# A change to a kernel

A Trainium2 kernel in Tile. Each change is traced through the code before it is run; then its result is given, and at the end why.

## The inputs

From the reference program:

~~~python
D_MODEL = 1024
BATCH = 1
SEQ = 1024
DEPTH = 1
GRID_W = 64
CTX_LEN = 256
A_HEADS = 4
A_DK = 128
A_DV = 128
A_KW = A_HEADS * A_DK
A_VW = A_HEADS * A_DV
A_CHUNK = 16
B_WIDTH = 1024
B_HEADDIM = 64
B_HEADS = B_WIDTH // B_HEADDIM
B_GROUPS = 4
B_HPG = B_HEADS // B_GROUPS
B_STATE = 128
B_CONV = 5
B_CONV_CH = B_WIDTH + 2 * B_GROUPS * B_STATE
B_CHUNK = 128
IN_SIZES = (A_KW, A_KW, A_KW, A_VW, A_VW, B_WIDTH, B_CONV_CH, B_HEADS, B_HEADS, D_MODEL, D_MODEL)
IN_COLS = sum(IN_SIZES)
IN_SPLITS = tuple(int(s) for s in np.cumsum(IN_SIZES)[:-1])
DN_ALPHA = (2 * DEPTH) ** 0.25
DN_BETA = (8 * DEPTH) ** -0.25
LN_EPS = 1e-5
RMS_EPS = 1e-6
F_FLOOR = 1e-30
kernel_name = "hybrid_hgrn2_ssd_prefix_dit"
_first_inputs = setup_inputs
_narrow_inputs = setup_inputs
~~~

The reference program's inputs, by name, type and shape:

~~~text
x: float32 [1, 1024, 1024]
c: float32 [1, 1024]
ctx: float32 [1, 256, 1024]
c_ctx: float32 [1024]
w_mod: float32 [1, 1024, 3072]
b_mod: float32 [1, 3072]
w_in: float32 [1, 1024, 7712]
a_lb_logits: float32 [2, 1, 512]
a_norm_w: float32 [1, 128]
b_conv_w: float32 [1, 5, 2048]
b_conv_b: float32 [1, 2048]
b_dt_bias: float32 [1, 2, 16]
b_a_log: float32 [1, 2, 16]
b_d: float32 [1, 16]
b_norm_w: float32 [1, 1024]
w_proj_a: float32 [1, 512, 1024]
w_proj_b: float32 [1, 1024, 1024]
w_out: float32 [1, 1024, 1024]
ln_g: float32 [1, 1024]
ln_b: float32 [1, 1024]
~~~

## The kernel

This version passes the check below. Parts that the changes do not touch are left out, as marked.

~~~python
from collections import deque
from itertools import chain, islice
import numpy as np
import concourse.bass as bass
from concourse import mybir
P = 128
HP = P // 2
D = 1024
KT = D // P
L = 1024
LC = 256
NT = L // P
NTC = LC // P
NTA = NT + NTC
ROW = 64
DN_ALPHA = 2.0 ** 0.25
LN_EPS = 1e-5
RMS_EPS = 1e-6
F_FLOOR = 1e-30
AH = 4
BH = 16
BG = 4
HPG = 4
O_Q, O_FF, O_FB, O_I, O_G, O_Z, O_X, O_DT, O_GA, O_GB = (
    0, 512, 1024, 1536, 2048, 2560, 3584, 5632, 5664, 6688)
LEVELS = (1, 2, 4, 8, 16, 32, 64)
AHEAD = 600
GRAIN = 512
FILL_T, FILL_A, FILL_B, FILL_L = 0.8, 0.8, 1.1, 1.2
OUT1, OUT2 = 1, 4
GATES = (1, 1, 1, 4)
F32 = mybir.dt.float32
F32R = mybir.dt.float32r
U8 = mybir.dt.uint8
AF = mybir.ActivationFunctionType
ALU = mybir.AluOpType
PSUM = bass.MemoryType.PSUM
DRAM = bass.MemoryType.DRAM
C_ID, C_LE, C_GE, C_ONE, C_SEL, C_TOT = 0, 128, 256, 384, 512, 576
def constants():
    r = np.arange(P)
    cols = [np.eye(P), r[:, None] <= r[None, :], r[:, None] >= r[None, :], np.ones((P, P)),
            np.tile(np.eye(2, 32).reshape(1, -1), (P, 1))]
    x = (r[:, None] % HP) ^ r[None, :HP]
    masks = [(x >= h) & (x < 2 * h) for h in LEVELS[:-1]]
    return (np.concatenate([np.asarray(a, np.float32) for a in cols], axis=1),
            np.concatenate(masks, axis=1).astype(np.float32))
def sub(t, base, dims):
    return bass.AP(t.tensor, t.offset + base, [list(t.ap[0])] + [list(d) for d in dims])
class Fill:
    def __init__(self):
        self.q = deque()
    def add(self, gen, name):
        self.q.append((name, gen))
    def step(self):
        while self.q:
            try:
                return next(self.q[0][1])
            except StopIteration:
                self.q.popleft()
        return None
    def until(self, name):
        while any(n == name for n, _ in self.q):
            self.step()
    def window(self, scan, rate):
        due = 0.0
        for w in scan:
            due += w * rate
            while due > 0:
                done = self.step()
                if done is None:
                    break
                due -= done
def hybrid(tc, x, c, ctx, c_ctx, w_mod, b_mod, w_in, lb_logits, a_norm_w, conv_w, conv_b, dt_bias,
# ... lines 75 to 77 left out
    V, S, T, G = nc.vector, nc.scalar, nc.tensor, nc.gpsimd
# ... lines 79 to 82 left out
    def pool(st, name, bufs=1, **kw):
        return st.enter_context(tc.tile_pool(name=name, bufs=bufs, **kw))
    with root:
# ... lines 86 to 88 left out
        dp = pool(root, "dram", space=DRAM)
        hp = pool(root, "h")
        def pj(name):
            return ps.tile([P, 512], F32, tag="pj", bufs=3, name=name)
        def sc(name):
            return ps.tile([P, 512], F32, tag="sc", bufs=5, name=name)
        def h4(name, dtype=F32, shape=(P, L)):
            return hp.tile(list(shape), dtype, tag="h4", bufs=20, name=name)
        first = [0]
        def ahead(n=AHEAD):
            return tc.high_priority(offset=max(0, min(n, tc.cur_priority - first[0])))
        cst = cp.tile([P, C_TOT], F32, name="cst")
# ... lines 101 to 103 left out
        m_le = cst[:, C_LE:C_LE + P]
        m_ge = cst[:, C_GE:C_GE + P]
        ones = cst[:, C_ONE:C_ONE + P]
        sel = lambda i: cst[:, C_SEL + i * 32:C_SEL + (i + 1) * 32]
        epsr = cp.tile([P, 1], F32, name="epsr")
        V.memset(epsr, RMS_EPS)
        epsl = cp.tile([P, 1], F32, name="epsl")
        V.memset(epsl, LN_EPS)
        ya_d = dp.tile([AH * P, L], F32, name="ya_d")
        yb_d = dp.tile([D, L], F32, name="yb_d")
        ga_d = dp.tile([D, L], F32, name="ga_d")
        gb_d = dp.tile([D, L], F32, name="gb_d")
        cum_d = dp.tile([2, BH, L], F32, name="cum_d")
        ecum_d = dp.tile([2, BH, L], F32, name="ecum_d")
        def split(raw, hi, lo):
            S.copy(hi, raw)
            V.tensor_tensor(lo, raw, hi, ALU.subtract)
        def load_w(src, kn, n, name, n_ahead=AHEAD):
            with ahead(n_ahead):
                raw = wp.tile([P, kn, n], F32, tag="wr", name=name + "r")
                hi = wp.tile([P, kn, n], F32R, tag="wh", name=name + "h")
                lo = wp.tile([P, kn, n], F32R, tag="wl", name=name + "l")
                nc.sync.dma_start(raw, src)
                split(raw, hi, lo)
            return hi, lo
        def mm3(dst, pairs, first=True, last=True):
            n = len(pairs)
            for i, ((ah, al), (bh, bl)) in enumerate(pairs):
                T.matmul(dst, ah, bh, start=(first and i == 0), stop=False)
                T.matmul(dst, al, bh, start=False, stop=False)
                T.matmul(dst, ah, bl, start=False, stop=(last and i == n - 1))
# ... lines 135 to 139 left out
        def hsl(k, t0, n):
            if t0 < L:
                return hh[k][:, t0:t0 + n], hl[k][:, t0:t0 + n]
            return hc[k // 4][:, k % 4, :], hc[2 + k // 4][:, k % 4, :]
        def w_col(col, name, n_ahead=AHEAD):
            return load_w(w_in3[:, :, col:col + P], KT, P, name, n_ahead)
        def proj(col, parts, name, w=None):
            hi, lo = w or w_col(col, name)
            for t0, n in parts:
                acc = pj(f"{name}_{t0}")
                mm3(acc[:, :n], [((hi[:, k, :], lo[:, k, :]), hsl(k, t0, n)) for k in range(KT)])
                yield t0, n, acc[:, :n]
        def proj_k(col, parts, name):
            hi, lo = w_col(col, name)
            accs = [pj(f"{name}_{t0}") for t0, n in parts]
            for k in range(KT):
                for (t0, n), acc in zip(parts, accs):
                    mm3(acc[:, :n], [((hi[:, k, :], lo[:, k, :]), hsl(k, t0, n))], first=(k == 0), last=(k == KT - 1))
            for (t0, n), acc in zip(parts, accs):
                yield t0, n, acc[:, :n]
        with ExitStack() as st:
            sp = pool(st, "stage")
            rv = lambda a, n: a.rearrange("(r p) -> r p", p=P)
            rowc = sp.tile([32, P], F32, name="rowc")
# ... lines 164 to 166 left out
            bd8 = sp.tile([8, 2], F32, name="bd8")
            G.dma_start(bd8, b_d[0].rearrange("(j i) -> j i", i=2))
            nrow = 33
            rows = sp.tile([P, P], F32, name="rows")
# ... lines 171 to 176 left out
            rows2 = sp.tile([P, P], F32, name="rows2")
            G.dma_start(rows2[:80, :], conv_w[0].rearrange("t (b p) -> (t b) p", p=P))
            bdr = sp.tile([8, 2, 64], F32, name="bdr")
            wms, xs = {}, {}
            def load_mod(k):
                for q_ in range(2):
                    w = sp.tile([P, 4, 2, P], F32, tag="wm", bufs=8, name=f"wm{k}_{q_}")
                    for s_ in range(2):
                        nc.sync.dma_start(w[:, :, s_, :], w_mod3[:, 4 * q_:4 * q_ + 4, s_, k * P:(k + 1) * P])
                    wms[k, q_] = w
            def load_x(src, i, n):
                for j in range(n):
                    xt = sp.tile([P, D], F32, name=f"xt{i + j}")
                    r = (i + j) % NT
                    nc.sync.dma_start(xt, src[r * P:(r + 1) * P, :])
                    xs[i + j] = xt
# ... lines 193 to 200 left out
            cact = cp.tile([P, 16], F32, name="cact")
            sg = sp.tile([P, 16], F32, name="sg")
# ... lines 203 to 206 left out
            c32 = sp.tile([P, KT, 32], F32, name="c32")
            V.memset(c32, 0.0)
            V.tensor_copy(c32[:, :, 0:2], cact[:].rearrange("p (a k) -> p k a", a=2))
            bm = cp.tile([P, 16], F32, name="bm")
            V.tensor_copy(bm[:, :8], tc_[:, 16:24])
            V.tensor_scalar(bm[:, 8:], tc_[:, 24:32], 1.0, None, ALU.add)
            par = cp.tile([P, 160], F32, name="par")
# ... lines 214 to 221 left out
            modc = cp.tile([P, 2, KT, 2], F32, name="modc")
            mods = {}
            def mod_mm(k):
                mods[k] = acc = sc(f"mod{k}")
                for q_ in range(2):
                    for kd in range(4):
                        T.matmul(acc[32 * kd:32 * kd + 32, :256].rearrange("p (a b) -> p a b", a=2),
                                 c32[:, 4 * q_ + kd, :], wms[k, q_][:, kd, :, :], start=(q_ == 0), stop=(q_ == 1))
            def mod_col(k):
                mrow = sp.tile([P, 256], F32, tag="mrow", bufs=2, name=f"mrow{k}")
                S.copy(mrow, mods[k][:, :256])
                tm = sc(f"tm{k}")
                for s_ in range(2):
                    T.transpose(tm[:, s_ * P:(s_ + 1) * P], mrow[:, s_ * P:(s_ + 1) * P], ident)
                ms = sp.tile([P, 2, 2], F32, tag="ms", bufs=2, name=f"ms{k}")
                V.tensor_reduce(ms, sub(tm[:], 0, [[P, 2], [1, 2], [32, 4]]), mybir.AxisListType.X, ALU.add)
                V.tensor_tensor(modc[:, :, k, :], ms, bm[:, k:16:8].unsqueeze(2).broadcast_to([P, 2, 2]), ALU.add)
            def h_part(k, t0, n):
                w = 0 if t0 < L else 1
                tx = sc(f"tx{t0}_{k}")
                for i in range(n // P):
                    T.transpose(tx[:, i * P:(i + 1) * P], xs[t0 // P + i][:, k * P:(k + 1) * P], ident)
                hm = sp.tile([P, 512], F32, tag="hm", bufs=3, name=f"hm{t0}_{k}")
                hi, lo = hsl(k, t0, n)
                scale, shift = modc[:, 1, k, w:w + 1], modc[:, 0, k, w:w + 1]
                S.activation(hi, tx[:, :n], AF.Identity, scale=scale, bias=shift)
                V.tensor_scalar(hm[:, :n], tx[:, :n], scale, shift, ALU.mult, ALU.add)
                (G if t0 else V).tensor_tensor(lo, hm[:, :n], hi, ALU.subtract)
            def d_part(k, t0):
                for d, wd_ in ((0, w_ff), (1, w_fb)):
                    mm3(accs[d, t0], [((wd_[0][:, k, :], wd_[1][:, k, :]), hsl(k, t0, 512))],
                        first=(k == 0), last=(k == KT - 1))
            lbc = cp.tile([P, 8], F32, name="lbc")
            oml = cp.tile([P, 8], F32, name="oml")
            def params():
# ... lines 257 to 263 left out
                sm = sp.tile([P, 8], F32, name="sm")
                mx = sp.tile([P, 8], F32, name="mx")
# ... lines 266 to 274 left out
            LATE = 3
# ... lines 276 to 297 left out
        tst = ExitStack()
        tp_ = pool(tst, "steps")
        NQ = 2 * NTA * BH
        DT = tp_.tile([P, 2, NTA, BH], F32, name="DT")
        NCU = tp_.tile([P, 2, NTA, BH], F32, name="NCU")
        WU = tp_.tile([P, 2, NTA, BH], F32, name="WU")
        DEC = tp_.tile([P, 2, NTA, BH], F32, name="DEC")
        gst = ExitStack()
        gp = pool(gst, "gla")
        mk8 = gp.tile([P, (len(LEVELS) - 1) * HP], U8, name="mk8")
        mk = gp.tile([P, L], F32, tag="KX", bufs=2, name="mk")[:, :(len(LEVELS) - 1) * HP]
        nc.sync.dma_start(mk, masks)
        V.tensor_copy(mk8, mk)
        NA = NTA * P
        def gt(tag, bufs, shape, name):
            return gp.tile([P] + list(shape), F32, tag=tag, bufs=bufs, name=name)
        def a_proj(h, u, pre=None):
            Tt = gt("T", 2, [2, NA], f"T{h}")
            for d, o in ((0, O_FF), (1, O_FB)):
                if pre is None:
                    gen = proj(o + h * P, parts_a, f"f{d}{h}")
                else:
                    gen = [(t0, n, pre[1][d, t0][:, :n]) for t0, n in parts_l]
                    gen = chain(gen, proj(0, parts_a[2:], f"f{d}{h}", w=pre[0][d]))
                for t0, n, acc in gen:
                    with ahead():
                        S.activation(Tt[:, d, t0:t0 + n], acc, AF.Sigmoid)
                    yield n / GRAIN
                V.tensor_scalar(Tt[:, d, :], Tt[:, d, :], oml[:, d * 4 + h:d * 4 + h + 1],
                                lbc[:, d * 4 + h:d * 4 + h + 1], ALU.mult, ALU.add)
            u["T"] = Tt
            vt = gt("vt", 2, [NTA, P], f"vt{h}")
            for t0, n, acc in proj(O_I + h * P, parts_a, f"i{h}"):
                with ahead():
                    iT = gt("kt", 3, [512], f"iT{h}_{t0}")
                    S.copy(iT[:, :n], acc)
                tv = sc(f"tv{h}_{t0}")
                for i in range(n // P):
                    T.transpose(tv[:, i * P:(i + 1) * P], iT[:, i * P:(i + 1) * P], ident)
                S.copy(vt[:, t0 // P:(t0 + n) // P, :], tv[:, :n].rearrange("p (a b) -> p a b", b=P))
                yield n / GRAIN
            u["v"] = vt
            q = gt("q", 2, [L], f"q{h}")
            for t0, n, acc in proj(O_Q + h * P, parts_l, f"q{h}"):
                with ahead():
                    S.copy(q[:, t0:t0 + n], acc)
                yield n / GRAIN
            u["q"] = q
        def a_gate(h, u):
            for t0, n, acc in proj(O_G + h * P, parts_l, f"g{h}"):
                with ahead():
                    if t0 == 0:
                        u["gs"] = gt("ky", 2, [L], f"gs{h}")
                    S.activation(u["gs"][:, t0:t0 + n], acc, AF.Silu)
                yield n / GRAIN
        def a_scan(h, u):
            Tt, vt, q = u["T"], u["v"], u["q"]
            K = gt("K", 1, [2, NA], f"K{h}")
            S.activation(K, Tt, AF.Identity, scale=-1.0, bias=1.0)
            V.tensor_scalar(Tt, Tt, F_FLOOR, None, ALU.max)
            Q = gt("Q", 1, [2, L], f"Q{h}")
# ... lines 359 to 363 left out
            PD = gt("PD", 1, [NT, HP], f"PD{h}")
# ... lines 365 to 371 left out
            for li, lv in enumerate(LEVELS):
                w = 2 * lv
                KX = gt("KX", 2, [L], f"KX{h}_{lv}")
# ... lines 375 to 386 left out
                else:
                    PT = gt("PT", 1, [NT, P], f"PT{h}")
# ... lines 389 to 427 left out
        def rms_rows(ss, n, alloc, name, queue=nc.sync):
            rs = cp.tile([P, P], F32, tag="rs", bufs=1, name=f"rs_{name}")
            S.activation(rs, ss[:, :P], AF.Sqrt, scale=1.0 / n, bias=epsr)
            V.reciprocal(rs, rs)
            rd = dp.tile([32, 4, P], F32, name=f"rd_{name}")
            queue.dma_start(bass.AP(rd.tensor, rd[:].offset, [[P, 4], [4 * P, 32], [1, P]]), rs)
            rb = alloc(f"rb_{name}")
            queue.dma_start(rb, bass.AP(rd.tensor, rd[:].offset, [[0, P], [1, L]]))
            return rb
        def a_out(h, u, PT, Sa, Q):
# ... lines 438 to 456 left out
            nc.sync.dma_start(ya_d[h * P:(h + 1) * P, :], gs)
        def gate_proj(o, dst, b, alloc, name, proj=proj):
            for t0, n, acc in proj(o + b * P, parts_l, f"{name}{b}"):
                with ahead():
                    g = alloc(f"{name}{b}_{t0}")
                    S.activation(g, acc, AF.Sigmoid)
                    nc.sync.dma_start(dst[b * P:(b + 1) * P, t0:t0 + n], g)
                yield n / GRAIN
        def time_steps():
            with ahead():
                wd_r = wp.tile([P, KT, 32], F32, tag="wr", name="wd_r")
                nc.sync.dma_start(wd_r, w_in3[:, :, O_DT:O_DT + 32])
                wd = wp.tile([P, KT, 2, 32], F32R, tag="wh", name="wd")
# ... lines 470 to 484 left out
            dtf, e, sr = (w1[:, i * NQ:(i + 1) * NQ] for i in range(3))
            yy, ac, daf = (w2[:, i * NQ:(i + 1) * NQ] for i in range(3))
            CUf, an, vecs = w3[:, :NQ], w3[:, NQ:NQ + 32], w4[:, :64]
            S.dma_start(vecs[:, :32], dt_bias[0].rearrange("d h -> (d h)").unsqueeze(0).broadcast_to([P, 32]))
            S.dma_start(vecs[:, 32:], a_log[0].rearrange("d h -> (d h)").unsqueeze(0).broadcast_to([P, 32]))
            S.activation(an, vecs[:, 32:], AF.Exp)
            V.tensor_scalar(an, an, -1.0, None, ALU.mult)
            bcast = lambda v: v.rearrange("p (d h) -> p d h", d=2).unsqueeze(2).broadcast_to([P, 2, NTA, BH])
# ... lines 493 to 513 left out
            V.scalar_tensor_tensor(ac, ac, 2.0, sr, ALU.add, ALU.mult)
            fl = lambda t: t[:].rearrange("p a b c -> p (a b c)")
            V.scalar_tensor_tensor(fl(DT), dtf, 0.0, ac, ALU.max, ALU.add)
            V.tensor_tensor(q4(daf), DT, bcast(an), ALU.mult)
# ... lines 518 to 522 left out
            T.matmul(to[:, :NQ], ones, daf, start=True, stop=True)
            S.copy(CUf, cu[:, :NQ])
            V.tensor_scalar(fl(NCU), cu[:, :NQ], -1.0, None, ALU.mult)
            S.activation(fl(DEC), to[:, :NQ], AF.Exp)
            V.tensor_tensor(fl(WU), to[:, :NQ], CUf, ALU.subtract)
            S.activation(fl(WU), fl(WU), AF.Exp)
            V.tensor_tensor(fl(WU), fl(WU), fl(DT), ALU.mult)
            yield 1.0
            crow, erow = gt("Q", 1, [2, L], "crow")[:BH], gt("S", 1, [2, L], "erow")[:BH]
            for d in range(2):
                for b in range(2):
                    tr = sc(f"cr{d}{b}")
                    for i in range(4):
                        T.transpose(tr[:BH, i * P:(i + 1) * P], q4(CUf)[:, d, b * 4 + i, :], ident)
                    S.copy(crow[:, d, b * 512:(b + 1) * 512], tr[:BH, :])
                    S.activation(erow[:, d, b * 512:(b + 1) * 512], tr[:BH, :], AF.Exp)
            nc.sync.dma_start(cum_d[:].rearrange("d h t -> h d t"), crow)
            nc.sync.dma_start(ecum_d[:].rearrange("d h t -> h d t"), erow)
# ... lines 541 to 543 left out
        for _ in range(2 * len(parts_a)):
# ... lines 545 to 560 left out
        def bt_(tag, bufs, shape, name):
            return bp.tile([P] + list(shape), F32, tag=tag, bufs=bufs, name=name)
        def conv(acc, n, dst, blk, row, name):
            with ahead():
                raw = bt_("raw", 2, [512], f"rw{name}")
                S.copy(raw[:, :n], acc)
                S.activation(dst, acc, AF.Identity, scale=cw_col(2, blk), bias=cb_col(blk))
            d3 = dst.rearrange("p (a b) -> p a b", b=row)
            r3 = raw[:, :n].rearrange("p (a b) -> p a b", b=row)
            for t, o in ((0, -2), (1, -1), (3, 1), (4, 2)):
                a, z = max(0, -o), row - max(0, o)
                V.scalar_tensor_tensor(d3[:, :, a:z], r3[:, :, a + o:z + o], cw_col(t, blk), d3[:, :, a:z],
                                       ALU.mult, ALU.add)
            S.activation(dst, dst, AF.Silu)
        def b_proj(g, u):
            xc = bt_("xc", 2, [2, L], f"xc{g}")
            xcc = bt_("xcc", 1, [2, LC], f"xcc{g}")
            for j in range(2):
                blk = 2 * g + j
                for t0, n, acc in proj(O_X + blk * P, parts_a, f"x{blk}"):
                    dst = xc[:, j, t0:t0 + n] if t0 < L else xcc[:, j, :]
                    conv(acc, n, dst, blk, ROW if t0 < L else LC, f"x{blk}_{t0}")
                    yield n / GRAIN
            Bc = bt_("bc", 3, [L], f"B{g}")
            Bcc = bt_("bcc", 1, [LC], f"Bc{g}")
            for t0, n, acc in proj(O_X + D + g * P, parts_a, f"B{g}"):
                dst = Bc[:, t0:t0 + n] if t0 < L else Bcc[:]
                conv(acc, n, dst, 8 + g, ROW if t0 < L else LC, f"B{g}_{t0}")
                yield n / GRAIN
            Cc = bt_("bc", 3, [L], f"C{g}")
            for t0, n, acc in proj(O_X + D + 512 + g * P, parts_l, f"C{g}"):
                conv(acc, n, Cc[:, t0:t0 + n], 12 + g, ROW, f"C{g}_{t0}")
                yield n / GRAIN
            u.update(xc=xc, xcc=xcc, B=Bc, Bc=Bcc, C=Cc)
        def b_scan(g, u):
            xc, Bc, Cc = u["xc"], u["B"], u["C"]
            xt = bt_("xt", 1, [NT, 2 * P], f"xt{g}")
            xtc = bt_("AM", 4, [NTC, 2 * P], f"xtc{g}")
            for i0 in (8, 0, 2, 4, 6):
                tx = sc(f"bx{g}_{i0}")
                for i in range(2):
                    for j in range(2):
                        src = xc[:, j, (i0 + i) * P:(i0 + i + 1) * P] if i0 < NT else u["xcc"][:, j, i * P:(i + 1) * P]
                        T.transpose(tx[:, i * 256 + j * P:i * 256 + (j + 1) * P], src, ident)
                S.copy(xt[:, i0:i0 + 2, :] if i0 < NT else xtc, tx[:].rearrange("p (a b) -> p a b", a=2))
            bt = bt_("ez", 3, [NT, P], f"bt{g}")
            btc = bt_("AM", 4, [NTC, P], f"btc{g}")
            for i0, n in ((8, 2), (0, 4), (4, 4)):
                tx = sc(f"bb{g}_{i0}")
                for i in range(n):
                    src = Bc[:, (i0 + i) * P:(i0 + i + 1) * P] if i0 < NT else u["Bc"][:, i * P:(i + 1) * P]
                    T.transpose(tx[:, i * P:(i + 1) * P], src, ident)
                S.copy(bt[:, i0:i0 + n, :] if i0 < NT else btc, tx[:, :n * P].rearrange("p (a b) -> p a b", a=n))
            yield 0.5
            x_tok = lambda i: xt[:, i, :] if i < NT else xtc[:, i - NT, :]
            b_tok = lambda i: bt[:, i, :] if i < NT else btc[:, i - NT, :]
            y = xc
            for j in range(2):
                S.activation(y[:, j, :], xc[:, j, :], AF.Copy, scale=bd_col(2 * g + j))
            CBu, CBl = bt_("CB", 2, [L], f"CBu{g}"), bt_("CB", 2, [L], f"CBl{g}")
            for b in range(2):
                cb = sc(f"cb{g}_{b}")
                for i in range(4):
                    t = (b * 4 + i) * P
                    T.matmul(cb[:, i * P:(i + 1) * P], Bc[:, t:t + P], Cc[:, t:t + P], start=True, stop=True)
                c3 = cb[:].rearrange("p (a b) -> p a b", b=P)
                for dst, m in ((CBu, m_le), (CBl, m_ge)):
                    V.tensor_tensor(dst[:, b * 512:(b + 1) * 512].rearrange("p (a b) -> p a b", b=P), c3,
                                    m.unsqueeze(1).broadcast_to([P, 4, P]), ALU.mult)
            yield 0.5
            orders = ((8, 9, 0, 1, 2, 3, 4, 5, 6, 7), (9, 8, 7, 6, 5, 4, 3, 2, 1, 0))
            prev = [None, None]
            ed = [None, None]
            for pos in range(NTA):
                for d in range(2):
                    i = orders[d][pos]
                    if i < NT:
                        b = i // 4
                        if pos == 2 or pos == 6:
                            ed[d] = bt_("ez", 3, [2, 512], f"e{g}_{d}_{b}")
                            for j in range(2):
                                h0 = HPG * g + 2 * j
                                src = ecum_d[d, h0, b * 512:b * 512 + 512]
                                nc.sync.dma_start(ed[d][:, j, :],
                                                  bass.AP(src.tensor, src.offset, [[L, 2], [0, 64], [1, 512]]))
                        it = sc(f"it{g}_{d}_{i}")
                        for j in range(2):
                            T.matmul(it[:, j * P:(j + 1) * P], prev[d][:, j * P:(j + 1) * P],
                                     Cc[:, i * P:(i + 1) * P], start=True, stop=True)
                        tm_ = bt_("t1", 4, [2, P], f"tm{g}_{d}_{i}")
                        off = (i % 4) * P
                        V.tensor_tensor(tm_, it[:, :256].rearrange("p (a b) -> p a b", b=P),
                                        ed[d][:, :, off:off + P], ALU.mult)
                        ysl = y[:, :, i * P:(i + 1) * P]
                        V.tensor_tensor(ysl, ysl, tm_, ALU.add)
                    if pos == NTA - 1:
                        continue
                    xw = bt_("t1", 4, [HPG, 64], f"xw{g}_{d}_{i}")
                    V.tensor_tensor(xw, x_tok(i).rearrange("p (a b) -> p a b", b=64),
                                    WU[:, d, i, HPG * g:HPG * (g + 1)].unsqueeze(2).broadcast_to([P, HPG, 64]),
                                    ALU.mult)
                    ub = sc(f"bu{g}_{d}_{i}")
                    T.matmul(ub[:, :256], b_tok(i), xw[:].rearrange("p a b -> p (a b)"), start=True, stop=True)
                    ns = bt_("st", 3, [256], f"st{g}_{d}_{i}")
                    if pos == 0:
                        S.copy(ns, ub[:, :256])
                    else:
                        for hq in range(HPG):
                            V.scalar_tensor_tensor(ns[:, hq * 64:(hq + 1) * 64], prev[d][:, hq * 64:(hq + 1) * 64],
                                                   DEC[:, d, i, HPG * g + hq:HPG * g + hq + 1],
                                                   ub[:, hq * 64:(hq + 1) * 64], ALU.mult, ALU.add)
                    prev[d] = ns
                    yield 0.3
            for j in range(2):
                for b in range(2):
                    yi = sc(f"yi{g}_{j}_{b}")
                    for hd_ in range(2):
                        hq = 2 * j + hd_
                        hd = HPG * g + hq
                        fg = bt_("fg", 2, [2, 512], f"fg{hd}_{b}")
                        src = cum_d[0, hd, b * 512:b * 512 + 512]
                        nc.sync.dma_start(fg, bass.AP(src.tensor, src.offset, [[0, P], [BH * L, 2], [1, 512]]))
                        A, M = bt_("AM", 4, [512], f"A{hd}_{b}"), bt_("AM", 4, [512], f"M{hd}_{b}")
                        for i in range(4):
                            t = b * 4 + i
                            sl, ts = slice(i * P, (i + 1) * P), slice(t * P, (t + 1) * P)
                            S.activation(A[:, sl], fg[:, 0, sl], AF.Identity, bias=NCU[:, 0, t, hd:hd + 1])
                            V.scalar_tensor_tensor(A[:, sl], fg[:, 1, sl], NCU[:, 1, t, hd:hd + 1], A[:, sl],
                                                   ALU.add, ALU.min)
                            S.activation(M[:, sl], CBl[:, ts], AF.Copy, scale=DT[:, 1, t, hd:hd + 1])
                            V.scalar_tensor_tensor(M[:, sl], CBu[:, ts], DT[:, 0, t, hd:hd + 1], M[:, sl],
                                                   ALU.mult, ALU.add)
                        S.activation(A, A, AF.Exp)
                        V.tensor_tensor(M, M, A, ALU.mult)
                        yield 0.6
                        for i in range(4):
                            t = b * 4 + i
                            T.matmul(yi[hd_ * 64:(hd_ + 1) * 64, i * P:(i + 1) * P], xt[:, t, hq * 64:(hq + 1) * 64],
                                     M[:, i * P:(i + 1) * P], start=True, stop=True)
                    ysl = y[:, j, b * 512:(b + 1) * 512]
                    V.tensor_tensor(ysl, ysl, yi, ALU.add)
            u["y"] = y
        yb = {}
        def z_proj(g, u):
            for j in range(2):
                blk = 2 * g + j
                zs = None
                for t0, n, acc in proj(O_Z + blk * P, parts_l, f"z{blk}"):
                    with ahead():
                        if zs is None:
                            zs = u[f"z{j}"] = bt_("z", 2, [L], f"z{blk}")
                        S.activation(zs[:, t0:t0 + n], acc, AF.Silu)
                    yield n / GRAIN
        def b_out(g, u):
            y = u["y"]
            fill.until(f"z{g}")
            ss = sc(f"bss{g}")
            for b in range(2):
                bs = slice(b * 512, (b + 1) * 512)
                sqs = [bt_("AM", 4, [512], f"sq{2 * g + j}_{b}") for j in range(2)]
                for j in range(2):
                    V.tensor_tensor(y[:, j, bs], y[:, j, bs], u[f"z{j}"][:, bs], ALU.mult)
                    S.activation(sqs[j], y[:, j, bs], AF.Square)
                G.tensor_tensor(sqs[0], sqs[0], sqs[1], ALU.add)
                yield 0.2
                for i in range(4):
                    T.matmul(ss[32 * i:32 * i + 32, :P], sel(b), sqs[0][:, i * P:(i + 1) * P],
                             start=(b == 0), stop=(b == 1))
            u["rb"] = rms_rows(ss, 2 * P, lambda n: bt_("ez", 3, [L], n), f"b{g}", nc.sync if g + 1 < BG else G)
        def b_scale(g, u):
            y, rb = u["y"], u["rb"]
            for j in range(2):
                blk = 2 * g + j
                V.scalar_tensor_tensor(y[:, j, :], y[:, j, :], nb_col(blk), rb, ALU.mult, ALU.mult)
                if g + 1 < BG:
                    nc.sync.dma_start(yb_d[blk * P:(blk + 1) * P, :], y[:, j, :])
                else:
                    yb[blk] = (h4(f"ybh{blk}", F32R), h4(f"ybl{blk}", F32R))
                    split(y[:, j, :], *yb[blk])
        def b_window(g):
            scan = b_scan(g, ub_[g])
            if g:
                yield from islice(scan, OUT1)
                yield from b_out(g - 1, ub_[g - 1])
                yield from islice(scan, OUT2)
                b_scale(g - 1, ub_[g - 1])
            yield from scan
            if g + 1 == BG:
                yield from b_out(g, ub_[g])
        gb_alloc = lambda n: bt_("raw", 2, [512], n)
        ub_ = [{} for _ in range(BG)]
        fill.add(b_proj(0, ub_[0]), "b0")
        fill.until("b0")
# ... lines 754 to 768 left out
        pb3 = w_pb[0].rearrange("(k p) c -> p k c", p=P)
        def load_y(src, k, hi, lo, raw, name):
            nc.sync.dma_start(raw, src[k * P:(k + 1) * P, :])
            split(raw, hi, lo)
            return hi, lo
# ... lines 774 to 790 left out
        with ExitStack() as st:
            fp = pool(st, "fin")
            def f4(name, dtype=F32, shape=(P, L)):
                return fp.tile(list(shape), dtype, tag="f4", bufs=24, name=name)
# ... lines 795 to 826 left out
            for nh in range(2):
                cs = slice(nh * 512, (nh + 1) * 512)
                wo = []
                for k in range(KT):
                    with ahead():
                        wr = wp.tile([P, 512], F32, tag="wr", name=f"wor{nh}_{k}")
# ... lines 833 to 836 left out
                for t in range(NT):
# ... lines 838 to 841 left out
                    if nh == 0:
                        rr.append(f4(f"r{t}"))
                        nc.sync.dma_start(rr[t], x2[ts, :])
                        st_.append(cp.tile([P, 2, 6], F32, name=f"bs{t}"))
                    r, bs = rr[t], st_[t]
                    go = wp.tile([P, 512], F32, tag="wh", name=f"go{nh}_{t}")
# ... lines 848 to 852 left out
                    mv = cp.tile([P, 4], F32, tag="mv", bufs=2, name=f"mv{t}")
# ... lines 854 to 860 left out
_INS = ['x', 'c', 'ctx', 'c_ctx', 'w_mod', 'b_mod', 'w_in', 'a_lb_logits', 'a_norm_w', 'b_conv_w', 'b_conv_b',
        'b_dt_bias', 'b_a_log', 'b_d', 'b_norm_w', 'w_proj_a', 'w_proj_b', 'w_out', 'ln_g', 'ln_b']
def kernel(**inputs):
# ... lines 864 to 868 left out
    for name, a in [(n, inputs[n]) for n in _INS] + list(zip(("consts", "masks"), constants())):
        a = np.ascontiguousarray(a)
        arrays[f"in_{name}_dram"] = a
        args.append(nc.dram_tensor(f"in_{name}_dram", a.shape, mybir.dt.from_np(a.dtype), kind="ExternalInput").ap())
    o = nc.dram_tensor("out_0_dram", (1, L, D), F32, kind="ExternalOutput").ap()
# ... lines 874 to 878 left out
~~~

## The check

Each version is built for the chip and then run in the instruction-level simulator with its race detector on. The run must end, and the outputs must be finite and agree with the reference within bounds. A version can fail by a data race, a semaphore race, a deadlock, NaN or inf, wrong values, a read of memory that it has not written, or a refusal by the build. The simulator fills memory that was never written with NaN and refuses most reads of bytes that still belong to an earlier tile. Tile gives a tile its slot at its first write; tiles of one tag take their slots in the order in which the code first writes them, while other ready work may be reordered; a deadlock over slots is found when the kernel is built.

## Change 1, to the kernel above

~~~diff
--- before.py
+++ after.py
@@ -29,6 +29,9 @@
 FILL_T, FILL_A, FILL_B, FILL_L = 0.8, 0.8, 1.1, 1.2
 OUT1, OUT2 = 1, 4
 GATES = (1, 1, 1, 4)
+REP = 8
+BIG = 3.0e38
+DT_MIN = 2.0 ** -60
 F32 = mybir.dt.float32
 F32R = mybir.dt.float32r
 U8 = mybir.dt.uint8
@@ -113,8 +116,7 @@
         yb_d = dp.tile([D, L], F32, name="yb_d")
         ga_d = dp.tile([D, L], F32, name="ga_d")
         gb_d = dp.tile([D, L], F32, name="gb_d")
-        cum_d = dp.tile([2, BH, L], F32, name="cum_d")
-        ecum_d = dp.tile([2, BH, L], F32, name="ecum_d")
+        cum_d = dp.tile([REP, 2, BH, L], F32, name="cum_d")
         def split(raw, hi, lo):
             S.copy(hi, raw)
             V.tensor_tensor(lo, raw, hi, ALU.subtract)
@@ -298,8 +300,7 @@
         tst = ExitStack()
         tp_ = pool(tst, "steps")
         NQ = 2 * NTA * BH
-        DT = tp_.tile([P, 2, NTA, BH], F32, name="DT")
-        NCU = tp_.tile([P, 2, NTA, BH], F32, name="NCU")
+        BIA = tp_.tile([P, 2, NTA, BH], F32, name="BIA")
         WU = tp_.tile([P, 2, NTA, BH], F32, name="WU")
         DEC = tp_.tile([P, 2, NTA, BH], F32, name="DEC")
         gst = ExitStack()
@@ -485,6 +486,7 @@
             dtf, e, sr = (w1[:, i * NQ:(i + 1) * NQ] for i in range(3))
             yy, ac, daf = (w2[:, i * NQ:(i + 1) * NQ] for i in range(3))
             CUf, an, vecs = w3[:, :NQ], w3[:, NQ:NQ + 32], w4[:, :64]
+            DTf, lnd = w3[:, 512:512 + NQ], w4[:, 512:512 + NQ]
             S.dma_start(vecs[:, :32], dt_bias[0].rearrange("d h -> (d h)").unsqueeze(0).broadcast_to([P, 32]))
             S.dma_start(vecs[:, 32:], a_log[0].rearrange("d h -> (d h)").unsqueeze(0).broadcast_to([P, 32]))
             S.activation(an, vecs[:, 32:], AF.Exp)
@@ -513,8 +515,11 @@
                 V.scalar_tensor_tensor(ac, ac, 2.0 / (2 * m + 1), yy, ALU.add, ALU.mult)
             V.scalar_tensor_tensor(ac, ac, 2.0, sr, ALU.add, ALU.mult)
             fl = lambda t: t[:].rearrange("p a b c -> p (a b c)")
-            V.scalar_tensor_tensor(fl(DT), dtf, 0.0, ac, ALU.max, ALU.add)
-            V.tensor_tensor(q4(daf), DT, bcast(an), ALU.mult)
+            V.scalar_tensor_tensor(DTf, dtf, 0.0, ac, ALU.max, ALU.add)
+            V.tensor_tensor(q4(daf), q4(DTf), bcast(an), ALU.mult)
+            V.tensor_scalar(lnd, DTf, DT_MIN, None, ALU.max)
+            S.activation(lnd, lnd, AF.Ln)
+            V.tensor_tensor(lnd, lnd, dtf, ALU.min)
             yield 3.0
             cu, to = sc("cu"), sc("to")
             N1 = NTA * BH
@@ -522,22 +527,21 @@
             T.matmul(cu[:, N1:2 * N1], m_ge, daf[:, N1:], start=True, stop=True)
             T.matmul(to[:, :NQ], ones, daf, start=True, stop=True)
             S.copy(CUf, cu[:, :NQ])
-            V.tensor_scalar(fl(NCU), cu[:, :NQ], -1.0, None, ALU.mult)
+            V.tensor_tensor(fl(BIA), lnd, cu[:, :NQ], ALU.subtract)
             S.activation(fl(DEC), to[:, :NQ], AF.Exp)
             V.tensor_tensor(fl(WU), to[:, :NQ], CUf, ALU.subtract)
             S.activation(fl(WU), fl(WU), AF.Exp)
-            V.tensor_tensor(fl(WU), fl(WU), fl(DT), ALU.mult)
+            V.tensor_tensor(fl(WU), fl(WU), DTf, ALU.mult)
             yield 1.0
-            crow, erow = gt("Q", 1, [2, L], "crow")[:BH], gt("S", 1, [2, L], "erow")[:BH]
+            crow = gt("Q", 1, [2, L], "crow")[:BH]
             for d in range(2):
                 for b in range(2):
                     tr = sc(f"cr{d}{b}")
                     for i in range(4):
                         T.transpose(tr[:BH, i * P:(i + 1) * P], q4(CUf)[:, d, b * 4 + i, :], ident)
                     S.copy(crow[:, d, b * 512:(b + 1) * 512], tr[:BH, :])
-                    S.activation(erow[:, d, b * 512:(b + 1) * 512], tr[:BH, :], AF.Exp)
-            nc.sync.dma_start(cum_d[:].rearrange("d h t -> h d t"), crow)
-            nc.sync.dma_start(ecum_d[:].rearrange("d h t -> h d t"), erow)
+            for r_ in range(REP):
+                nc.sync.dma_start(cum_d[r_].rearrange("d h t -> h d t"), crow)
         fill = Fill()
         ua = [{} for _ in range(AH)]
         fill.add(a_proj(0, ua[0], ((w_ff, w_fb), accs)), "a0")
@@ -561,16 +565,14 @@
         def bt_(tag, bufs, shape, name):
             return bp.tile([P] + list(shape), F32, tag=tag, bufs=bufs, name=name)
         def conv(acc, n, dst, blk, row, name):
+            d3 = dst.rearrange("p (a b) -> p a b", b=row)
+            r3 = acc.rearrange("p (a b) -> p a b", b=row)
             with ahead():
-                raw = bt_("raw", 2, [512], f"rw{name}")
-                S.copy(raw[:, :n], acc)
                 S.activation(dst, acc, AF.Identity, scale=cw_col(2, blk), bias=cb_col(blk))
-            d3 = dst.rearrange("p (a b) -> p a b", b=row)
-            r3 = raw[:, :n].rearrange("p (a b) -> p a b", b=row)
-            for t, o in ((0, -2), (1, -1), (3, 1), (4, 2)):
-                a, z = max(0, -o), row - max(0, o)
-                V.scalar_tensor_tensor(d3[:, :, a:z], r3[:, :, a + o:z + o], cw_col(t, blk), d3[:, :, a:z],
-                                       ALU.mult, ALU.add)
+                for t, o in ((0, -2), (1, -1), (3, 1), (4, 2)):
+                    a, z = max(0, -o), row - max(0, o)
+                    V.scalar_tensor_tensor(d3[:, :, a:z], r3[:, :, a + o:z + o], cw_col(t, blk), d3[:, :, a:z],
+                                           ALU.mult, ALU.add)
             S.activation(dst, dst, AF.Silu)
         def b_proj(g, u):
             xc = bt_("xc", 2, [2, L], f"xc{g}")
@@ -592,113 +594,104 @@
                 conv(acc, n, Cc[:, t0:t0 + n], 12 + g, ROW, f"C{g}_{t0}")
                 yield n / GRAIN
             u.update(xc=xc, xcc=xcc, B=Bc, Bc=Bcc, C=Cc)
+        orders = ((8, 9, 0, 1, 2, 3, 4, 5, 6, 7), (9, 8, 7, 6, 5, 4, 3, 2, 1, 0))
         def b_scan(g, u):
             xc, Bc, Cc = u["xc"], u["B"], u["C"]
             xt = bt_("xt", 1, [NT, 2 * P], f"xt{g}")
-            xtc = bt_("AM", 4, [NTC, 2 * P], f"xtc{g}")
+            tokc = bt_("W", 5, [NTC, 3 * P], f"tokc{g}")
             for i0 in (8, 0, 2, 4, 6):
                 tx = sc(f"bx{g}_{i0}")
                 for i in range(2):
                     for j in range(2):
                         src = xc[:, j, (i0 + i) * P:(i0 + i + 1) * P] if i0 < NT else u["xcc"][:, j, i * P:(i + 1) * P]
                         T.transpose(tx[:, i * 256 + j * P:i * 256 + (j + 1) * P], src, ident)
-                S.copy(xt[:, i0:i0 + 2, :] if i0 < NT else xtc, tx[:].rearrange("p (a b) -> p a b", a=2))
-            bt = bt_("ez", 3, [NT, P], f"bt{g}")
-            btc = bt_("AM", 4, [NTC, P], f"btc{g}")
+                S.copy(xt[:, i0:i0 + 2, :] if i0 < NT else tokc[:, :, :2 * P], tx[:].rearrange("p (a b) -> p a b", a=2))
+            bt = bt_("W", 5, [NT, P], f"bt{g}")
             for i0, n in ((8, 2), (0, 4), (4, 4)):
                 tx = sc(f"bb{g}_{i0}")
                 for i in range(n):
                     src = Bc[:, (i0 + i) * P:(i0 + i + 1) * P] if i0 < NT else u["Bc"][:, i * P:(i + 1) * P]
                     T.transpose(tx[:, i * P:(i + 1) * P], src, ident)
-                S.copy(bt[:, i0:i0 + n, :] if i0 < NT else btc, tx[:, :n * P].rearrange("p (a b) -> p a b", a=n))
-            yield 0.5
-            x_tok = lambda i: xt[:, i, :] if i < NT else xtc[:, i - NT, :]
-            b_tok = lambda i: bt[:, i, :] if i < NT else btc[:, i - NT, :]
-            y = xc
-            for j in range(2):
-                S.activation(y[:, j, :], xc[:, j, :], AF.Copy, scale=bd_col(2 * g + j))
-            CBu, CBl = bt_("CB", 2, [L], f"CBu{g}"), bt_("CB", 2, [L], f"CBl{g}")
+                S.copy(bt[:, i0:i0 + n, :] if i0 < NT else tokc[:, :, 2 * P:],
+                       tx[:, :n * P].rearrange("p (a b) -> p a b", a=n))
+            yield 1.0
+            b_tok = lambda i: bt[:, i, :] if i < NT else tokc[:, i - NT, 2 * P:]
+            CB = bt_("CB", 1, [2, L], f"CB{g}")
             for b in range(2):
                 cb = sc(f"cb{g}_{b}")
                 for i in range(4):
                     t = (b * 4 + i) * P
                     T.matmul(cb[:, i * P:(i + 1) * P], Bc[:, t:t + P], Cc[:, t:t + P], start=True, stop=True)
                 c3 = cb[:].rearrange("p (a b) -> p a b", b=P)
-                for dst, m in ((CBu, m_le), (CBl, m_ge)):
-                    V.tensor_tensor(dst[:, b * 512:(b + 1) * 512].rearrange("p (a b) -> p a b", b=P), c3,
+                for d, m in ((0, m_le), (1, m_ge)):
+                    V.tensor_tensor(CB[:, d, b * 512:(b + 1) * 512].rearrange("p (a b) -> p a b", b=P), c3,
                                     m.unsqueeze(1).broadcast_to([P, 4, P]), ALU.mult)
-            yield 0.5
-            orders = ((8, 9, 0, 1, 2, 3, 4, 5, 6, 7), (9, 8, 7, 6, 5, 4, 3, 2, 1, 0))
-            prev = [None, None]
-            ed = [None, None]
-            for pos in range(NTA):
-                for d in range(2):
-                    i = orders[d][pos]
-                    if i < NT:
-                        b = i // 4
-                        if pos == 2 or pos == 6:
-                            ed[d] = bt_("ez", 3, [2, 512], f"e{g}_{d}_{b}")
-                            for j in range(2):
-                                h0 = HPG * g + 2 * j
-                                src = ecum_d[d, h0, b * 512:b * 512 + 512]
-                                nc.sync.dma_start(ed[d][:, j, :],
-                                                  bass.AP(src.tensor, src.offset, [[L, 2], [0, 64], [1, 512]]))
-                        it = sc(f"it{g}_{d}_{i}")
-                        for j in range(2):
-                            T.matmul(it[:, j * P:(j + 1) * P], prev[d][:, j * P:(j + 1) * P],
-                                     Cc[:, i * P:(i + 1) * P], start=True, stop=True)
-                        tm_ = bt_("t1", 4, [2, P], f"tm{g}_{d}_{i}")
-                        off = (i % 4) * P
-                        V.tensor_tensor(tm_, it[:, :256].rearrange("p (a b) -> p a b", b=P),
-                                        ed[d][:, :, off:off + P], ALU.mult)
-                        ysl = y[:, :, i * P:(i + 1) * P]
-                        V.tensor_tensor(ysl, ysl, tm_, ALU.add)
-                    if pos == NTA - 1:
-                        continue
-                    xw = bt_("t1", 4, [HPG, 64], f"xw{g}_{d}_{i}")
-                    V.tensor_tensor(xw, x_tok(i).rearrange("p (a b) -> p a b", b=64),
-                                    WU[:, d, i, HPG * g:HPG * (g + 1)].unsqueeze(2).broadcast_to([P, HPG, 64]),
-                                    ALU.mult)
-                    ub = sc(f"bu{g}_{d}_{i}")
-                    T.matmul(ub[:, :256], b_tok(i), xw[:].rearrange("p a b -> p (a b)"), start=True, stop=True)
-                    ns = bt_("st", 3, [256], f"st{g}_{d}_{i}")
-                    if pos == 0:
-                        S.copy(ns, ub[:, :256])
-                    else:
-                        for hq in range(HPG):
-                            V.scalar_tensor_tensor(ns[:, hq * 64:(hq + 1) * 64], prev[d][:, hq * 64:(hq + 1) * 64],
-                                                   DEC[:, d, i, HPG * g + hq:HPG * g + hq + 1],
-                                                   ub[:, hq * 64:(hq + 1) * 64], ALU.mult, ALU.add)
-                    prev[d] = ns
-                    yield 0.3
+            yield 1.0
+            St = bt_("St", 1, [NT, 2, 256], f"St{g}")
+            prev = None
+            for pos in range(NTA - 1):
+                i0, i1 = orders[0][pos], orders[1][pos]
+                by_h = lambda t_: sub(t_[:], i0 * BH + HPG * g, [[(NTA + i1 - i0) * BH, 2], [1, HPG], [0, 64]])
+                if pos < NTC:
+                    xs_ = sub(tokc[:], (i0 - NT) * 3 * P, [[(i1 - i0) * 3 * P, 2], [64, HPG], [1, 64]])
+                else:
+                    xs_ = sub(xt[:], i0 * 256, [[(i1 - i0) * 256, 2], [64, HPG], [1, 64]])
+                xw = bt_("W", 5, [2, 256], f"xw{g}_{pos}")
+                xw4 = xw[:].rearrange("p d (a b) -> p d a b", b=64)
+                G.tensor_tensor(xw4, xs_, by_h(WU), ALU.mult)
+                ub = sc(f"bu{g}_{pos}")
+                for d, i in ((0, i0), (1, i1)):
+                    T.matmul(ub[:, d * 256:(d + 1) * 256], b_tok(i), xw[:, d, :], start=True, stop=True)
+                ub3 = ub[:].rearrange("p (d b) -> p d b", d=2)
+                if pos == 0:
+                    s0 = bt_("W", 5, [2, 256], f"s0{g}")
+                    prev = s0[:]
+                    S.copy(prev, ub3)
+                else:
+                    cur = St[:, pos - 1]
+                    V.tensor_tensor(cur.rearrange("p d (a b) -> p d a b", b=64),
+                                    prev.rearrange("p d (a b) -> p d a b", b=64), by_h(DEC), ALU.mult)
+                    V.tensor_tensor(cur, cur, ub3, ALU.add)
+                    prev = cur
+                yield 0.35
+            y = xc
             for j in range(2):
                 for b in range(2):
+                    bs = slice(b * 512, (b + 1) * 512)
+                    Ls, Cs = [], []
+                    for hd_ in range(2):
+                        hd = HPG * g + 2 * j + hd_
+                        fg = bt_("W", 5, [2, 512], f"fg{hd}_{b}")
+                        src = cum_d[0, 0, hd, b * 512:b * 512 + 512]
+                        for r_ in range(REP):
+                            w = P // REP
+                            nc.sync.dma_start(fg[r_ * w:(r_ + 1) * w],
+                                              bass.AP(src.tensor, src.offset + r_ * 2 * BH * L, [[0, w], [BH * L, 2], [1, 512]]))
+                        Lm = bt_("W", 5, [2, 512], f"L{hd}_{b}")
+                        for d in range(2):
+                            for i in range(4):
+                                sl = slice(i * P, (i + 1) * P)
+                                S.activation(Lm[:, d, sl], fg[:, d, sl], AF.Exp, bias=BIA[:, d, b * 4 + i, hd:hd + 1])
+                        S.activation(fg, fg, AF.Exp)
+                        V.scalar_tensor_tensor(Lm, Lm, BIG, CB[:, :, bs], ALU.min, ALU.mult)
+                        G.tensor_tensor(Lm[:, 0, :], Lm[:, 0, :], Lm[:, 1, :], ALU.add)
+                        V.tensor_tensor(fg, fg, Cc[:, bs].unsqueeze(1).broadcast_to([P, 2, 512]), ALU.mult)
+                        Ls.append(Lm)
+                        Cs.append(fg)
+                        yield 0.6
                     yi = sc(f"yi{g}_{j}_{b}")
-                    for hd_ in range(2):
-                        hq = 2 * j + hd_
-                        hd = HPG * g + hq
-                        fg = bt_("fg", 2, [2, 512], f"fg{hd}_{b}")
-                        src = cum_d[0, hd, b * 512:b * 512 + 512]
-                        nc.sync.dma_start(fg, bass.AP(src.tensor, src.offset, [[0, P], [BH * L, 2], [1, 512]]))
-                        A, M = bt_("AM", 4, [512], f"A{hd}_{b}"), bt_("AM", 4, [512], f"M{hd}_{b}")
-                        for i in range(4):
-                            t = b * 4 + i
-                            sl, ts = slice(i * P, (i + 1) * P), slice(t * P, (t + 1) * P)
-                            S.activation(A[:, sl], fg[:, 0, sl], AF.Identity, bias=NCU[:, 0, t, hd:hd + 1])
-                            V.scalar_tensor_tensor(A[:, sl], fg[:, 1, sl], NCU[:, 1, t, hd:hd + 1], A[:, sl],
-                                                   ALU.add, ALU.min)
-                            S.activation(M[:, sl], CBl[:, ts], AF.Copy, scale=DT[:, 1, t, hd:hd + 1])
-                            V.scalar_tensor_tensor(M[:, sl], CBu[:, ts], DT[:, 0, t, hd:hd + 1], M[:, sl],
-                                                   ALU.mult, ALU.add)
-                        S.activation(A, A, AF.Exp)
-                        V.tensor_tensor(M, M, A, ALU.mult)
-                        yield 0.6
-                        for i in range(4):
-                            t = b * 4 + i
-                            T.matmul(yi[hd_ * 64:(hd_ + 1) * 64, i * P:(i + 1) * P], xt[:, t, hq * 64:(hq + 1) * 64],
-                                     M[:, i * P:(i + 1) * P], start=True, stop=True)
-                    ysl = y[:, j, b * 512:(b + 1) * 512]
-                    V.tensor_tensor(ysl, ysl, yi, ALU.add)
+                    for i in range(4):
+                        t = b * 4 + i
+                        sl = slice(i * P, (i + 1) * P)
+                        for step in range(3):
+                            for hd_ in range(2):
+                                hs = slice((2 * j + hd_) * 64, (2 * j + hd_ + 1) * 64)
+                                if step == 0:
+                                    a, r = xt[:, t, hs], Ls[hd_][:, 0, sl]
+                                else:
+                                    a, r = St[:, t if step == 1 else NT - 1 - t, step - 1, hs], Cs[hd_][:, step - 1, sl]
+                                T.matmul(yi[hd_ * 64:(hd_ + 1) * 64, sl], a, r, start=(step == 0), stop=(step == 2))
+                    V.scalar_tensor_tensor(y[:, j, bs], xc[:, j, bs], bd_col(2 * g + j), yi, ALU.mult, ALU.add)
             u["y"] = y
         yb = {}
         def z_proj(g, u):
@@ -717,7 +710,8 @@
             ss = sc(f"bss{g}")
             for b in range(2):
                 bs = slice(b * 512, (b + 1) * 512)
-                sqs = [bt_("AM", 4, [512], f"sq{2 * g + j}_{b}") for j in range(2)]
+                sqt = bt_("W", 5, [2, 512], f"sq{g}_{b}")
+                sqs = [sqt[:, 0, :], sqt[:, 1, :]]
                 for j in range(2):
                     V.tensor_tensor(y[:, j, bs], y[:, j, bs], u[f"z{j}"][:, bs], ALU.mult)
                     S.activation(sqs[j], y[:, j, bs], AF.Square)
@@ -726,7 +720,7 @@
                 for i in range(4):
                     T.matmul(ss[32 * i:32 * i + 32, :P], sel(b), sqs[0][:, i * P:(i + 1) * P],
                              start=(b == 0), stop=(b == 1))
-            u["rb"] = rms_rows(ss, 2 * P, lambda n: bt_("ez", 3, [L], n), f"b{g}", nc.sync if g + 1 < BG else G)
+            u["rb"] = rms_rows(ss, 2 * P, lambda n: bt_("W", 5, [L], n), f"b{g}", nc.sync if g + 1 < BG else G)
         def b_scale(g, u):
             y, rb = u["y"], u["rb"]
             for j in range(2):
@@ -747,7 +741,7 @@
             yield from scan
             if g + 1 == BG:
                 yield from b_out(g, ub_[g])
-        gb_alloc = lambda n: bt_("raw", 2, [512], n)
+        gb_alloc = lambda n: bt_("gb", 2, [512], n)
         ub_ = [{} for _ in range(BG)]
         fill.add(b_proj(0, ub_[0]), "b0")
         fill.until("b0")
~~~

### Trace

1. The hunks in order.
- Constants `REP = 8`, `BIG`, `DT_MIN` are added.
- `cum_d` becomes [8, 2, 16, 1024] in DRAM and `ecum_d` goes.
- `DT` and `NCU` are replaced by `BIA`.
- `time_steps` gets views `DTf = w3[:, 512:832]` and `lnd = w4[:, 512:832]` (NQ = 320). It computes `lnd = min(ln(max(DTf, DT_MIN)), dtf)` and `BIA = lnd - cu`, drops `erow`, and stores `crow` eight times.
- `conv` reads `acc` from PSUM; tag "raw" goes.
- `b_scan`: the tags AM, ez, t1, st and fg merge into "W" (5 slots), `CB` is [2, L], and `St` is [8, 2, 256]. Both directions share `ub`, and `yi` accumulates in three steps.
- `b_out` takes `sqt` and `rb` from "W".
- `gb_alloc` uses tag "gb".

2. `time_steps`. The allocation of `w3` and `w4` is left out. `w1` and `w2` hold 960 columns. In `w3`, `CUf` takes 0..319 and `an` takes 320..351; in `w4`, `vecs` takes 0..63. Columns 512..831 overlap neither.
Does `min(lnd, dtf)` alter ln(DT)? The printed form `max(dtf, 0) + ac` is softplus with `dtf` as its argument. Softplus(x) = ln(1+e^x) ≤ e^x, so ln DT ≤ x, and the minimum changes nothing except when the clamp at 2^-60 bites. There it returns x, which is about ln softplus(x).
`DTf` is written before its reads in `daf`, `lnd` and `WU`. `V.tensor_tensor(fl(BIA), lnd, cu...)` has one PSUM input, which is legal.

3. `cum_d` addressing. The read offset is `r_ * 2 * BH * L`, the replica stride. The pattern `[[0, w], [BH * L, 2], [1, 512]]` with w = 16 fills `fg[16r:16r+16]`. The last read is r = 7, d = 1, hd = 15, b = 1, and it ends at element 8·32768 − 1, the last one of the tile. All eight replicas are written in the `r_` loop, and the AP names the tile's tensor, so the write-to-read dependency is tracked.

4. `conv`. Each `scalar_tensor_tensor` now has `r3` in PSUM, with `d3` and the scalar in SBUF: one PSUM tensor input. ScalarE and VectorE both read the bank of `acc`. The Trainium skill, PSUM — Partial Sum Buffer, states that two engines reading one bank and quadrant at once collide. Here the first VectorE tap reads `d3`, which the `S.activation(dst, acc, ...)` writes, so it starts after ScalarE has finished with the bank. The closing Silu touches only `dst`. The "pj" slot is held longer, but its readers depend on nothing later than themselves.

5. State loop indices.
- pos 0: i0 = 8, i1 = 9. `by_h` base 128+4g, stride (10+1)·16 = 176, lands on [1, 9]. `xs_` base 0, step 384.
- pos 1: i0 = 9, i1 = 8. `xs_` base 384, step −384. `by_h` stride 144 gives 144+144 = 288 = 160+128, which is [1, 8].
- pos 2: i0 = 0, i1 = 7, step 1792.
- pos 6: i0 = 4, i1 = 3, step −256.
- pos 8: i0 = 6, i1 = 1, step −1280, reaching 256.

All steps fit 16 bits and stay inside the row; they are element steps on SBUF operands with three free dims. `G.tensor_tensor(xw4, xs_, by_h(WU))` touches SBUF only. Both `ub` matmuls have start and stop on disjoint halves, so nothing accumulates.
`St[:, pos-1]` is the state after `pos`. Forward chunk t sits at position t+2 and needs the state after t+1, which is `St[:, t, 0]`. Backward chunk t sits at position 9−t and needs the state after 8−t, which is `St[:, 7−t, 1]`. Both match the matmul operands, and slots 0..7 are all written for pos 1..8.

6. Intra-chunk values. The old form was (CBu·DT0 + CBl·DT1)·exp(min(Δ0, Δ1)), where the minimum selects the valid direction and both differences are 0 on the diagonal. The new form is the sum over d of exp(fg_d − cu_d + ln DT_d)·CB_d, the same on unmasked entries.
On masked entries the exponent can be positive, and `S.activation(Lm..., AF.Exp, bias=BIA...)` can overflow above about 88. Does inf reach the output? `V.scalar_tensor_tensor(Lm, Lm, BIG, CB, ALU.min, ALU.mult)` clamps to 3e38, and the masked `CB` is 0, so the product is 0. An inf can exist briefly inside `Lm`, depending on the input values, and the check bounds only the outputs.
`S.activation(fg, fg, AF.Exp)` follows the eight reads of `fg` and has arguments ≤ 0. Scaling the columns of `Cc` by exp(cum) equals the old scaling after the matmul.

7. `yi` accumulation. For one i the order is step 0 (hd_ 0, hd_ 1), step 1, step 2. The same PSUM page says a `first_mm` clears bits over the bank times the quadrants written. hd_ 0 writes partitions 0–63 and hd_ 1 writes 64–127, so the second start leaves the first group's bits alone. The start for i+1 comes after group i has stopped and clears bits only. The final `scalar_tensor_tensor` writes `y` in place over `xc`, after the transposes of `xc` have read it.

8. Slots of "W" (4 KiB each, 5 slots). For g = 0 the write order is tokc, bt, xw0, s0, xw1, and so on. tokc dies at pos 1, s0 at pos 1, and bt at pos 8, so at most four are live.
For g ≥ 1, with `OUT1 = 1`, the order is:
- tokc, bt, then the first yield.
- sq_0, sq_1, rb(g−1). This is five tiles, and both sq tiles die at their `ss` matmuls.
- `OUT2 = 4` covers CB and pos 0, 1, 2. Live are tokc, bt and rb, plus xw0 and s0 in the freed sq slots. xw1 needs xw0 released: its readers are the `ub` matmuls at pos 0, which need nothing later. xw2 takes the slot of tokc, s0 or xw1.
- `b_scale` then reads rb, which releases it.

In the head loop, fg, Lm, fg, Lm are four live tiles until the `yi` matmuls. The next fg takes the fifth slot, and the next Lm waits on those matmuls, which depend on nothing after it.
For g = 3, sq_0, sq_1 and rb follow the last matmuls. The final `b_scale(3)` lies in left-out lines. `fill.until` allocates no "W" tile. The printed lines give no cycle.

9. Other tags. `St`, `CB` and `xt` have one slot each, and their readers end in the same scan before the next writer. Removing `erow` drops one use of tag "S" and no wait that a printed line needs. For "sc", `ss` plus short-lived tiles stay under 5.

10. Space per partition. Removed: raw 4, AM 8, ez 12, t1 4, st 3, fg 8 KiB, for 39 KiB. Added: W 20, St 16, gb 4 KiB, for 40 KiB. CB stays at 8 KiB. The "steps" pool loses one 1280-byte tile. The net is +1024 − 1280 = −256 bytes while "steps" is open, and the total cannot be formed from the printed lines.

11. Weighing. No fault is certain. The possible ones, in the order they would be met, are a space or operand refusal at the build (steps 5 and 10), a slot cycle through unseen lines, and a transient inf. The riskiest new access is the Exp into `Lm` on masked entries, closed by the `ALU.min` with `BIG` ahead of the mask product. The forecast is a pass.

Verdict before the run: it passes the check (chance of passing: 66 in 100).

### Result

The version produced NaN or inf.

~~~text
NonfiniteError: dt.float32@fg3_0_5056_set:[[1024, 128], [1, 128]]_acted has 91 nonfinite elements, 0.555419921875%
~~~

## Trying a fix

Step 6 found this overflow but wrongly excused it. The message covers one [128, 128] slice of `fg3_0` (hd 3, b 0); 91/16384 is its 0.5554 %. The checker rejects the `AF.Exp` result before `BIG` clamps it. A repair must cap the biased exponent before Exp.

~~~diff
--- before.py
+++ after.py
@@ -31,5 +31,5 @@
 GATES = (1, 1, 1, 4)
 REP = 8
-BIG = 3.0e38
+E_MAX = 80.0
 DT_MIN = 2.0 ** -60
 F32 = mybir.dt.float32
@@ -672,7 +672,9 @@
                             for i in range(4):
                                 sl = slice(i * P, (i + 1) * P)
-                                S.activation(Lm[:, d, sl], fg[:, d, sl], AF.Exp, bias=BIA[:, d, b * 4 + i, hd:hd + 1])
+                                S.activation(Lm[:, d, sl], fg[:, d, sl], AF.Identity, bias=BIA[:, d, b * 4 + i, hd:hd + 1])
+                        V.tensor_scalar(Lm, Lm, E_MAX, None, ALU.min)
+                        S.activation(Lm, Lm, AF.Exp)
                         S.activation(fg, fg, AF.Exp)
-                        V.scalar_tensor_tensor(Lm, Lm, BIG, CB[:, :, bs], ALU.min, ALU.mult)
+                        V.tensor_tensor(Lm, Lm, CB[:, :, bs], ALU.mult)
                         G.tensor_tensor(Lm[:, 0, :], Lm[:, 0, :], Lm[:, 1, :], ALU.add)
                         V.tensor_tensor(fg, fg, Cc[:, bs].unsqueeze(1).broadcast_to([P, 2, 512]), ALU.mult)
~~~

Exp now sees at most 80 and gives about 5.5e34, finite in fp32; masked `CB` still makes the product 0, and unmasked exponents lie far below 80. No tile or slot is added, only two in-place passes over `Lm`, in forms the passing kernel used. The remaining risk is a second fault in the code after this point, such as the three-step sum in `yi`, which the stopped run never reached. A pass is expected. Chance of passing: 86 in 100.

The patched version passed the check.

The patched version passed, so no nonfinite value was left where the check tests for one. It was not run on a chip. The cap keeps the Exp result finite and adds no slot or wait beyond the two in-place passes. It gives up the bias fused into Exp. The forecast's "which the stopped run never reached" is false: with five "W" slots, `fg3_0` could be written only after the `yi` matmuls of `j = 0`, `b = 0`.

## Why change 1 failed

The rule is the simulator's: it refuses a nonfinite value at the activation that produces it, whatever a later clamp and mask would make of it. The original kernel took the minimum over both directions ahead of `S.activation(A, A, AF.Exp)`, which kept the argument at or below 0. By the code, min(inf, 3e38) times a zero mask gives 0, so likely only the checker objects. The patched code gives the same 0 on those entries, so the patch likely quiets the check and mends no wrong output.

The trace in hindsight. Step 6 found the overflow and dismissed it: "the check bounds only the outputs." The check also lists "NaN or inf" among the failures without limiting it to the outputs. Step 11 then called the Exp "closed by the `ALU.min` with `BIG`", but that clamp runs after the Exp and cannot stop the inf from being produced.

The code showed two signs. The diff removed the `ALU.min` that stood before the old Exp, and a constant `BIG = 3.0e38` has no purpose there unless overflow is expected. The size of the exponent over a 128-token chunk was never estimated.

The indices, slot counts and byte sums of steps 3, 5, 8 and 10 recount correctly, and the patched version leaves the lines they rest on as they are.

To carry over. When a change moves a clamp from before an Exp to after it, bound the Exp argument on the masked entries too: this simulator rejects an inf at the activation that produces it, even where a later min and a zero mask would remove it.
